# Conv-output projection moved into the seven-product pipelined scheme, with new placement of activation tiles and accumulators

A Trainium2 kernel in Tile, reviewed for correctness before it was run.

## The reference

~~~python
import jax, jax.numpy as jnp
from jax import lax
import numpy as np
D_MODEL = 2048
BATCH = 1
SEQ = 512
DEPTH = 1
CONV_WIDTH = D_MODEL // 2
CONV_K = 3
HEAD_DIM = 128
ATTN_WIDTH = D_MODEL // 2
N_HEADS = ATTN_WIDTH // HEAD_DIM
D_FF = 4 * D_MODEL
BLOCK_Q = 128
EPS = 1e-6
SPLIT_SIZES = (CONV_WIDTH, CONV_WIDTH, CONV_WIDTH,
               ATTN_WIDTH, ATTN_WIDTH, ATTN_WIDTH,
               N_HEADS, D_MODEL, D_MODEL)
IN_COLS = sum(SPLIT_SIZES)
SPLIT_POINTS = tuple(int(v) for v in np.cumsum(SPLIT_SIZES)[:-1])
kernel_name = "hybrid_conv_fox_gated_block"
def rmsnorm(x, g):
    xf = x.astype(jnp.float32)
    y = xf * lax.rsqrt(jnp.mean(xf * xf, axis=-1, keepdims=True) + EPS)
    return (y * g.astype(jnp.float32)).astype(x.dtype)
def causal_dwconv(u, w):
    s = u.shape[1]
    up = jnp.pad(u, ((0, 0), (CONV_K - 1, 0), (0, 0)))
    y = w[0] * up[:, 0:s, :]
    for j in range(1, CONV_K):
        y = y + w[j] * up[:, j:j + s, :]
    return y
def forgetting_attention(q, k, v, log_f):
    b, s, h, d = q.shape
    nb = s // BLOCK_Q
    c = jnp.cumsum(log_f, axis=1).transpose(0, 2, 1)
    qh = q.transpose(0, 2, 1, 3)
    kh = k.transpose(0, 2, 1, 3)
    vh = v.transpose(0, 2, 1, 3)
    scale = float(d) ** -0.5
    q_blocks = qh.reshape(b, h, nb, BLOCK_Q, d).transpose(2, 0, 1, 3, 4)
    c_blocks = c.reshape(b, h, nb, BLOCK_Q).transpose(2, 0, 1, 3)
    k_pos = jnp.arange(s)
    def one_block(args):
        qb, cb, i = args
        logits = jnp.einsum('bhqd,bhkd->bhqk', qb, kh).astype(jnp.float32) * scale
        logits = logits + cb[..., :, None] - c[..., None, :]
        q_pos = i * BLOCK_Q + jnp.arange(BLOCK_Q)
        causal = k_pos[None, :] <= q_pos[:, None]
        logits = jnp.where(causal, logits, -jnp.inf)
        p = jax.nn.softmax(logits, axis=-1)
        return jnp.einsum('bhqk,bhkd->bhqd', p.astype(vh.dtype), vh)
    out = lax.map(one_block, (q_blocks, c_blocks, jnp.arange(nb)))
    return out.transpose(1, 0, 3, 2, 4).reshape(b, s, h * d)
def setup_inputs(seed: int = 0) -> dict:
    key = jax.random.key(seed)
    ks = jax.random.split(key, 14)
    nrm = jax.random.normal
    x = nrm(ks[0], (BATCH, SEQ, D_MODEL), jnp.float32)
    g_mix = 1.0 + 0.02 * nrm(ks[1], (DEPTH, D_MODEL), jnp.float32)
    w_in = nrm(ks[2], (DEPTH, D_MODEL, IN_COLS), jnp.float32) * D_MODEL ** -0.5
    b_f = 2.0 + 0.5 * nrm(ks[3], (DEPTH, N_HEADS), jnp.float32)
    b_gate = 0.02 * nrm(ks[4], (DEPTH, 2 * D_MODEL), jnp.float32)
    conv_w = nrm(ks[5], (DEPTH, CONV_K, CONV_WIDTH), jnp.float32) * CONV_K ** -0.5
    w_conv_out = nrm(ks[6], (DEPTH, CONV_WIDTH, D_MODEL), jnp.float32) * CONV_WIDTH ** -0.5
    w_attn_out = nrm(ks[7], (DEPTH, ATTN_WIDTH, D_MODEL), jnp.float32) * ATTN_WIDTH ** -0.5
    w_mix_out = nrm(ks[8], (DEPTH, D_MODEL, D_MODEL), jnp.float32) * D_MODEL ** -0.5
    g_mlp = 1.0 + 0.02 * nrm(ks[9], (DEPTH, D_MODEL), jnp.float32)
    w_ff1 = nrm(ks[10], (DEPTH, D_MODEL, D_FF), jnp.float32) * D_MODEL ** -0.5
    w_ff2 = nrm(ks[11], (DEPTH, D_FF, D_MODEL), jnp.float32) * D_FF ** -0.5
    g_final = 1.0 + 0.02 * nrm(ks[12], (D_MODEL,), jnp.float32)
    return {"x": x, "g_mix": g_mix, "w_in": w_in, "b_f": b_f, "b_gate": b_gate,
            "conv_w": conv_w, "w_conv_out": w_conv_out, "w_attn_out": w_attn_out,
            "w_mix_out": w_mix_out, "g_mlp": g_mlp, "w_ff1": w_ff1, "w_ff2": w_ff2,
            "g_final": g_final}
def reference(x, g_mix, w_in, b_f, b_gate, conv_w, w_conv_out, w_attn_out,
              w_mix_out, g_mlp, w_ff1, w_ff2, g_final):
    b, s, _ = x.shape
    for l in range(DEPTH):
        h = rmsnorm(x, g_mix[l])
        z = jnp.einsum('bsd,dc->bsc', h, w_in[l])
        cb, cc, cv, q, k, v, f_logit, gate_c, gate_a = jnp.split(z, SPLIT_POINTS, axis=-1)
        conv_y = cb * causal_dwconv(cc * cv, conv_w[l])
        conv_branch = jnp.einsum('bsc,cd->bsd', conv_y, w_conv_out[l])
        log_f = jax.nn.log_sigmoid(f_logit.astype(jnp.float32) + b_f[l].astype(jnp.float32))
        attn = forgetting_attention(q.reshape(b, s, N_HEADS, HEAD_DIM),
                                    k.reshape(b, s, N_HEADS, HEAD_DIM),
                                    v.reshape(b, s, N_HEADS, HEAD_DIM), log_f)
        attn_branch = jnp.einsum('bsc,cd->bsd', attn, w_attn_out[l])
        gc = jax.nn.sigmoid(gate_c + b_gate[l, :D_MODEL])
        ga = jax.nn.sigmoid(gate_a + b_gate[l, D_MODEL:])
        merged = gc * conv_branch + ga * attn_branch
        x = x + jnp.einsum('bsd,de->bse', merged, w_mix_out[l])
        h = rmsnorm(x, g_mlp[l])
        u = jnp.square(jax.nn.relu(jnp.einsum('bsd,df->bsf', h, w_ff1[l])))
        x = x + jnp.einsum('bsf,fd->bsd', u, w_ff2[l])
    return rmsnorm(x, g_final)
_drawn_inputs = setup_inputs
def setup_inputs(seed=0):
    import zlib
    import numpy as np
    out = dict(_drawn_inputs(seed))
    spreads = {}
    factors = {'g_mix': 2.867, 'b_gate': 8.0, 'g_mlp': 11.716, 'g_final': 8.474}
    for name, (base, spread) in spreads.items():
        noise = np.random.default_rng([zlib.crc32(name.encode()), seed]).standard_normal(out[name].shape)
        drawn = base * np.exp(spread * noise) if base else spread * noise
        out[name] = __import__('jax').numpy.asarray(drawn.astype(out[name].dtype))
    for name, factor in factors.items():
        out[name] = (out[name] * factor).astype(out[name].dtype)
    return out
~~~

## The kernel before

This version passed the check below.

Parts that the change does not touch are left out, as marked.

~~~python
from contextlib import ExitStack
import concourse.bass as bass
import concourse.tile as tile
from concourse import mybir
from concourse._compat import with_exitstack
from concourse.masks import make_identity
F32 = mybir.dt.float32
F32R = mybir.dt.float32r
BF16 = mybir.dt.bfloat16
AF = mybir.ActivationFunctionType
ALU = mybir.AluOpType
AX = mybir.AxisListType
P = 128
S = 512
D = 2048
KT = D // P
NT = S // P
HS = S // 2
CW = D // 2
CT = CW // P
AW = D // 2
NH = AW // P
DFF = 4 * D
EPS = 1e-6
NEG = -1.0e30
COL_K, COL_Q = 3 * CW + AW, 3 * CW
COL_AV = 3 * CW + 2 * AW
COL_F = COL_AV + AW
COL_GC = COL_F + NH
COL_GA = COL_GC + D
VW = AW // 4
V1W = (AW // 2 + NH) // 2
QSCALE = float(P) ** -0.5
WBUF, SHIFT, PAD = 33 * 64, 16, 16
ORDER = ("A11", "A12", "S4", "S2", "S3", "S1", "A22")
SUMS = ((1, 2), (3, 4))
DIRECT = ((1, 0), (1, 1), (1, 2))
LATER = ((0, 2), (3, 3))
PLACE = {"A11": 0, "A12": 1, "S4": 2, "S2": 3, "S1": 4, "S3": 5, "A22": 6}
@with_exitstack
def tile_hybrid_block(ctx: ExitStack, tc, x, g_mix, w_in, b_f, b_gate, conv_w, w_conv_out,
                      w_attn_out, w_mix_out, g_mlp, w_ff1, w_ff2, g_final, out):
    nc = tc.nc
    x, out = x[0], out[0]
    w_in, w_conv_out, w_attn_out, w_mix_out = w_in[0], w_conv_out[0], w_attn_out[0], w_mix_out[0]
    w_ff1, w_ff2 = w_ff1[0], w_ff2[0]
    const = ctx.enter_context(tc.tile_pool(name="const", bufs=1))
    stat = ctx.enter_context(tc.tile_pool(name="stat", bufs=2))
    main = ctx.enter_context(tc.tile_pool(name="main", bufs=1))
    pp = ExitStack()
    psum = pp.enter_context(tc.tile_pool(name="psum", bufs=1, space=bass.MemoryType.PSUM, reuse_waits="tile"))
    dram = ctx.enter_context(tc.tile_pool(name="dram", bufs=1, space=bass.MemoryType.DRAM))
    def phase(name):
        return tc.tile_pool(name=name, bufs=1, reuse_waits="tile")
    def bank(i, name):
        return psum.tile([P, S], F32, tag=f"p{i}", name=name)
    def pair(i, dt, name):
        return main.tile([P, 2, D], dt, tag=f"t{i}", name=name)
    def otile(shape, name, dt=F32):
        return main.tile(shape, dt, tag="o", name=name, bufs=5)
    v_d = dram.tile([NT, P, AW], F32, name="v_d")
    kq_d = dram.tile([2, NH, P, S], F32, name="kq_d")
    z_d = dram.tile([3, CT, P, S], F32, name="z_d")
    g_d = dram.tile([2, KT, P, S], F32, name="g_d")
    y_d = dram.tile([CT, P, S], F32, name="y_d")
    a_d = dram.tile([CT, P, S], F32, name="a_d")
    x1_d = dram.tile([NT, P, D], F32, name="x1_d")
    s_d = [dram.tile([P, 2, 4, 7, HS], F32, name=f"s_d{i}") for i in range(DFF // 1024)]
    warm = const.tile([P, 1], F32, name="warm")
    nc.vector.memset(warm, 0.0)
    nc.scalar.activation(out=warm, in_=warm, func=AF.Square)
    ident = const.tile([P, P], F32, name="ident")
    make_identity(nc, ident)
    mhalf = const.tile([P, 1], F32, name="mhalf")
    nc.gpsimd.memset(mhalf, -0.5)
    NV = 4 * KT + 3 * CT
    cols = const.tile([P, NV], F32, name="cols")
    bf = const.tile([P, NH], F32, name="bf")
    fl = const.tile([P, NT, NH], F32, name="fl")
    gmixT, gmlpT = cols[:, 0:KT], cols[:, KT:2 * KT]
    bgT = cols[:, 2 * KT:4 * KT]
    cwT = cols[:, 4 * KT:]
    def split(src, hi, lo):
        nc.scalar.activation(out=hi, in_=src, func=AF.Copy)
        nc.vector.tensor_tensor(out=lo, in0=src, in1=hi.bitcast(F32), op=ALU.subtract)
    def sub(out, a, b):
        nc.vector.tensor_tensor(out=out, in0=a, in1=b, op=ALU.subtract)
    def add(out, a, b):
        nc.vector.tensor_tensor(out=out, in0=a, in1=b, op=ALU.add)
    def parts(shape, at=0):
        q, w = shape[1:]
        return tuple(main.tile([P, WBUF], F32R, tag=tag, name=tag, bufs=2)[:, at:at + q * w]
                     .rearrange("p (q c) -> p q c", q=q) for tag in ("th", "tl"))
    otile([P, 2, V1W], "lay")
    for i in range(4):
        main.tile([P, KT // 2, V1W], F32, tag=f"x{i}", name="lay")
    main.tile([P, PAD], F32, tag="pad", name="lay")
    parts([P, 4, S])
    for i in range(7):
        pair(i, F32, "lay")
    for i in range(8):
        bank(i, "lay")
    def mm_cols(ps, Sx, hi, lo, first, extra=None, late=0):
        ps = ps[0].rearrange("p (j s) -> p j s", j=2)
        nq = hi.shape[1]
        for qs in (range(nq - late), range(nq - late, nq)):
            for part, q in [(part, q) for part in range(2) for q in qs]:
                Sh, Sl = Sx(q)
                if extra == "first" and part == 0 and q == 0:
                    nc.tensor.matmul(ps[:, 0, :192], hi[:, q, :P], Sh[:, :192], start=True, stop=False,
                                     skip_group_check=True)
                elif extra and extra != "first" and part == 0:
                    extra(q, Sh, hi[:, q, :])
                for j in range(2):
                    o, js = ps[:, j, :], slice(j * P, (j + 1) * P)
# ... lines 116 to 119 left out
                    else:
                        nc.tensor.matmul(o, lo[:, q, js], Sh, start=False, stop=q == nq - 1, skip_group_check=True)
    def mm_rows(ps, Sx, hi, lo, first):
        nq, w = hi.shape[1], hi.shape[2]
        nb = Sx(0)[0].shape[-1] // P
        outs = [ps[b][:, :w] if len(ps) == nb else ps[0][:, b * w:(b + 1) * w] for b in range(nb)]
        blocks = [slice(b * P, (b + 1) * P) for b in range(nb)]
        for part in range(2):
            for q in range(nq):
# ... lines 129 to 135 left out
                else:
                    for o, ts in zip(outs, blocks):
                        nc.tensor.matmul(o, Sh[:, ts], lo[:, q, :], start=False, stop=q == nq - 1,
                                         skip_group_check=True)
    def mm_blocks(ps, Sx, hi, lo, first, blocks=(0, 1)):
        for b in blocks:
            ts = slice(b * P, (b + 1) * P)
            mm_rows((ps[b],), lambda q: tuple(e[:, ts] for e in Sx(q)), hi, lo, first)
    def moving(t):
        return lambda q: (t[:, 0, q, :], t[:, 1, q, :])
    free = [0, 1, 2, 3]
    class Pipe:
        def __init__(self):
            self.cur = self.last = self.old = None
            self.todo, self.n, self.visits = {}, 0, []
        def fill(self, wait, work):
            self.todo.setdefault(self.n + wait, []).append(work)
        def drain(self):
            for n in sorted(self.todo):
                for work in self.todo.pop(n):
                    work()
        def step(self, p=None, sub=None, after=None, early=None, guest=False):
            last, cur, old = self.last, self.cur, self.old
            self.last, self.old = cur, last
            if early:
                last.evict()
                early(p)
            visit = self.visits.pop(0) if guest and self.visits else None
            if visit:
                p.high()
                visit.first()
            if sub:
                sub()
            if p:
                p.split()
            if visit:
                visit.second()
            if after:
                after()
            if last and not early:
                last.evict()
            if old:
                old.finish()
            for work in self.todo.pop(self.n, ()):
                work()
            if cur:
# ... lines 182 to 187 left out
    pipe = Pipe()
    class Product:
        def __init__(self, mm, ps, first, move, src, shape, shift, extra=None):
            self.mm, self.ps, self.first, self.move, self.src = mm, ps, first, move, src
            self.shape, self.shift, self.more = shape, shift, extra if isinstance(extra, tuple) else (extra,) if extra else ()
            self.hi, self.evict, self.finish = None, lambda: None, lambda: None
        def high(self):
            self.hi, self.lo = parts(self.shape, self.shift)
            nc.scalar.activation(out=self.hi, in_=self.src, func=AF.Copy)
        def split(self):
            if self.hi is None:
                self.high()
            sub(self.lo, self.src, self.hi.bitcast(F32))
        def go(self):
            self.mm(self.ps(), self.move, self.hi, self.lo, self.first, *self.more)
    class Group:
        order = ((0, 0), (1, 0), (1, 1), (0, 1))
        def __init__(self, view, c1, c2, w, ST, mm, banks, put, scale=1.0, extra={}):
            self.extra = extra
            self.view, self.cs, self.w, self.ST, self.mm, self.banks = view, (c1, c2), w, ST, mm, banks
            self.put, self.scale, self.at, self.X, self.A = put, scale, {}, {}, {}
        def load(self, i, j):
            t = main.tile([P, KT // 2, self.w], F32, tag=f"x{free[0]}", name=f"x{i}{j}")
            self.at[i, j] = free.pop(0)
            c = self.cs[j]
            src = self.view[:, c:c + self.w].rearrange("(q two p) c -> two p q c", two=2, p=P)
            nc.sync.dma_start(out=t, in_=src[i])
            self.X[i, j] = t
        def acc(self, which):
            def ps():
                if which not in self.A:
                    self.A[which] = [bank(i, which) for i in self.banks["abcd".index(which)]]
                return self.A[which]
            return ps
        def product(self, n, ij, which, first):
            return Product(self.mm, self.acc(which), first, self.ST(n), self.X[ij], [P, KT // 2, self.w],
                           SHIFT if self.w == HS else 0, self.extra.get(n))
        def snap(self, which, scale=1.0):
            s, ps = otile([P, 2, self.w], "o"), self.A[which]
            if len(ps) == 1:
                nc.scalar.activation(out=s, in_=ps[0][:, :2 * self.w].rearrange("p (b c) -> p b c", b=2), func=AF.Copy,
                                     scale=scale)
            else:
                for b in range(2):
                    nc.scalar.activation(out=s[:, b, :], in_=ps[b][:, :self.w], func=AF.Copy, scale=scale)
            return s
        def plus(self, s, which, scale=1.0):
            ps = self.A[which]
            if len(ps) == 1:
                pairs = [(s, ps[0][:, :2 * self.w].rearrange("p (b c) -> p b c", b=2))]
            else:
                pairs = [(s[:, b, :], ps[b][:, :self.w]) for b in range(2)]
            for o, p in pairs:
                if scale == 1.0:
                    add(o, p, o)
                else:
                    nc.vector.scalar_tensor_tensor(out=o, in0=p, scalar=scale, in1=o, op0=ALU.mult, op1=ALU.add)
        def done(self, *ij):
            free.append(self.at.pop(ij))
            self.X.pop(ij)
        def begin(self, keep=False, late=False):
            r = self.r = {}
            for ij in ((0, 0), (1, 0)):
                if ij not in self.at:
                    self.load(*ij)
            p = self.product("A11", (0, 0), "a", True)
            def evict():
                r["s1"] = self.snap("a")
            p.evict = evict
            pipe.step(p, guest=True)
            p = self.product("A12", (1, 0), "b", True)
            p.evict = lambda: self.plus(r["s1"], "b")
            p.finish = lambda: self.put(0, 0, r["s1"])
            if keep and not late:
                for ij in ((1, 1), (0, 1)):
                    if ij not in self.at:
                        self.load(*ij)
                self.turns = self.turned()
            else:
                self.turns = None
            pipe.step(p, after=next(self.turns) if self.turns else None)
            if not keep:
                self.done(0, 0)
                self.done(1, 0)
        def turned(self, two=False):
            x00, x01, x10, x11 = (self.X[ij] for ij in ((0, 0), (0, 1), (1, 0), (1, 1)))
            def both():
                sub(x01, x11, x01)
                add(x00, x00, x01)
            if two:
                yield both
            else:
                yield lambda: sub(x01, x11, x01)
                yield lambda: add(x00, x00, x01)
            yield lambda: sub(x10, x10, x00)
            yield lambda: sub(x11, x11, x00)
            yield None
            yield None
        def rest(self, ahead=None, hook=lambda n: None):
            r = self.r
            for ij in ((1, 1), (0, 1), (0, 0), (1, 0)):
                if ij not in self.at:
                    self.load(*ij)
            turns = self.turns or self.turned(True)
            def fetch():
                if ahead:
                    ahead.load(*ahead.order[len(ahead.at)])
            def s3():
                r["d1"] = self.snap("d", self.scale)
            def s2():
                r["s2"] = self.snap("a")
            def s1():
                r["s4"] = self.snap("a", self.scale)
                add(r["d1"], r["d1"], r["s4"])
                self.plus(r["s4"], "c", self.scale)
            def put1():
                self.put(1, 1, r["d1"])
                self.put(0, 1, r["s4"])
            pipe.step(self.product("S4", (1, 1), "c", True), after=next(turns), guest=True)
            hook("S4")
            p = self.product("S3", (0, 1), "d", True)
            p.evict = s3
            pipe.step(p, after=next(turns))
            hook("S3")
            self.done(0, 1)
            fetch()
            p = self.product("S2", (0, 0), "a", False)
            p.evict = s2
            pipe.step(p, after=next(turns), guest=True)
            hook("S2")
            p = self.product("A22", (1, 0), "d", False)
            p.evict, p.finish = lambda: self.plus(r["s2"], "d"), lambda: self.put(1, 0, r["s2"])
            pipe.step(p, after=next(turns), guest=True)
            self.done(0, 0)
            fetch()
            self.done(1, 0)
            fetch()
            hook("A22")
            p = self.product("S1", (1, 1), "a", False)
            p.evict, p.finish = s1, put1
            pipe.step(p, guest=True)
            self.done(1, 1)
            fetch()
            hook("S1")
    def chain(groups, ahead=None, hook=lambda n: None):
        for g, after in zip(groups, groups[1:] + [None]):
            if "a" not in g.A:
                g.begin(True)
            g.rest(*((after,) if after else (ahead, hook)))
    def manual():
        E = mybir.EngineType
        return tc.manual_schedule(engines={E.PE, E.DVE, E.Activation, E.Pool, E.SP})
    def eights(t, w=S):
        return tuple(t[:, e].rearrange("p (k s) -> p k s", s=w) for e in range(2))
    def wchunk(view, k0, c0, slot):
        raw = main.tile([P, 4, S], F32, tag=f"x{slot}", name="raw")
        nc.sync.dma_start(out=raw, in_=view[k0 * P:(k0 + 4) * P, c0:c0 + S].rearrange("(q p) c -> p q c", p=P))
        hi, lo = parts([P, 4, S])
        split(raw, hi, lo)
        return hi, lo
    turns = [0]
    def slot(slots):
        turns[0] += 1
        return slots[turns[0] % len(slots)]
    def gemm_t(view, kt, c0, act, banks, consume, slots=(0, 3, 2)):
        ps = [bank(i, "pt") for i in banks]
        for k0 in range(0, kt, 4):
# ... lines 355 to 361 left out
        for j in range(4):
            consume(j, ps[j])
    def mm3(ps, xh, xl, hi, lo, first, last):
        nc.tensor.matmul(ps, xh, hi, start=first, stop=False)
        nc.tensor.matmul(ps, xh, lo, start=False, stop=False)
        nc.tensor.matmul(ps, xl, hi, start=False, stop=last)
    def gemm_n(view, kt, c0, act, banks, consume, toks=range(NT), slots=(0, 3, 2), between={}):
        ps = {t: bank(i, "pn") for t, i in zip(toks, banks)}
        for k0 in range(0, kt, 4):
            hi, lo = wchunk(view, k0, c0, slot(slots))
            for q in range(4):
                k = k0 + q
                A = {t: act(k, t) for t in toks}
# ... lines 375 to 380 left out
    def rstd_of(part):
        n = part.shape[1] if len(part.shape) == 3 else 1
        v, r = (stat.tile([P, 2], F32, tag=name, name=name)[:, :n] for name in ("v", "r"))
        nc.vector.tensor_reduce(out=v, in_=part, axis=AX.X, op=ALU.add)
        nc.gpsimd.tensor_tensor(out=r, in0=v, in1=mhalf.to_broadcast([P, n]) if n > 1 else mhalf, op=ALU.pow)
        return r
    def square_part(src, part, junk):
        nc.scalar.activation(out=junk, in_=src, func=AF.Square, scale=D ** -0.5, accum_out=part)
    class Quarters:
        def __init__(self, ph, gT):
# ... lines 391 to 395 left out
            self.h2 = self.quad(ph.tile([P, 2, D], F32, tag="h", name="h2"))
            self.H = {(0, 0): self.h1[:, 1], (1, 0): self.h1[:, 0], (0, 1): self.h2[:, 1], (1, 1): self.h2[:, 0]}
        def moving(self, n):
            return moving(self.ST[n])
        def quad(self, t):
            return t.rearrange("p e (q s) -> p e q s", q=KT // 2)
        def tiles(self, n):
            self.ST[n] = self.quad(pair(PLACE[n], F32R, n))
        def put(self, n, src, ts=slice(0, HS)):
            split(src[:, :, ts], self.ST[n][:, 0, :, ts], self.ST[n][:, 1, :, ts])
        def block(self, xt, part, t):
            r = rstd_of(part)
            i, ts = t // 2, slice(t % 2 * P, (t % 2 + 1) * P)
            dg = const.tile([P, P], F32, tag="dg", name="dg", bufs=2)
# ... lines 410 to 425 left out
        def sums(self):
            H = self.H
# ... lines 428 to 438 left out
    for t in range(NT):
# ... lines 440 to 444 left out
        if t == 0:
            rows = main.tile([NV, P], F32, tag="x3", name="rows")
# ... lines 447 to 455 left out
    ss1 = const.tile([P, NT, 5], F32, name="ss1")
# ... lines 457 to 470 left out
    def store_v(c0, w):
        def put(i, j, v):
            c = c0 + j * w
            n = min(w, AW - c)
# ... lines 475 to 478 left out
    def store_kq(hp):
        def put(i, j, v):
            nc.gpsimd.dma_start(out=kq_d[j, 2 * hp:2 * hp + 2, :, i * HS:(i + 1) * HS].rearrange("b p c -> p b c"), in_=v)
        return put
    cV = COL_AV + AW // 2
    gV1 = Group(w_in, cV, cV + V1W, V1W, Q1.moving, mm_rows, ((0, 1), (2, 3), (6, 7), (4, 5)), store_v(AW // 2, V1W))
    gV0 = Group(w_in, COL_AV, COL_AV + VW, VW, Q1.moving, mm_rows, ((4,), (3,), (6,), (7,)), store_v(0, VW))
    def kq(hp, banks):
        return Group(w_in, COL_K + hp * HS, COL_Q + hp * HS, HS, Q1.moving, mm_cols, banks, store_kq(hp), QSCALE,
                     extra={"S3": "first", "S4": "first"} if hp == 0 else {"S3": "first"})
# ... lines 489 to 499 left out
    def at(name, tag, shape=None, dt=F32):
        return pb.tile(shape or [P, S], dt, tag=tag, name=name, bufs=1 + (tag == "vv"))
    TAGS = ("kT", "qT", "vv", "p", "pt", "vv")
# ... lines 503 to 508 left out
    identb = const.tile([P, P], BF16, name="identb")
    nc.vector.tensor_copy(identb, ident)
    maskb = const.tile([P, P], BF16, name="maskb")
# ... lines 512 to 514 left out
    cparts = pb.tile([96, S], BF16, name="cparts")
    nc.gpsimd.memset(cparts, 0.0)
    sel = pb.tile([96, NH, P], BF16, name="sel")
# ... lines 518 to 521 left out
    fa, lf = const.tile([P, NT, NH], F32, name="fa"), const.tile([P, NT, NH], F32, name="lf")
    cn = const.tile([P, NT, NH], F32, name="cn")
# ... lines 524 to 529 left out
    class Visit:
        def __init__(self, first, second=lambda: None):
            self.first, self.second = first, second
    made = {}
# ... lines 534 to 552 left out
    ROWS = ((0, 1), (2,), (3,))
    class Rows:
        def __init__(self, h, rows):
            self.h, self.at, self.n = h, [], 0
            for qi in rows:
# ... lines 558 to 573 left out
        def weigh(self):
            self.p, self.sm, bias = at("p", "p"), [], []
            for qi, c in self.at:
                nm = stat.tile([P, 1], F32, tag="nm", name="nm")
                nc.vector.tensor_reduce(out=nm, in_=self.sc[:, c:c + (qi + 1) * P], axis=AX.X, op=ALU.max, negate=True)
                bias.append(stat.tile([P, 1], F32, tag="bias", name="bias"))
                c_q = cn[:, qi, self.h:self.h + 1]
                nc.vector.scalar_tensor_tensor(out=bias[-1], in0=nm, scalar=c_q, in1=c_q, op0=ALU.subtract, op1=ALU.add)
            for (qi, c), b in zip(self.at, bias):
                self.sm.append(stat.tile([P, 1], F32, tag="sm", name="sm"))
                cs = slice(c, c + (qi + 1) * P)
                nc.scalar.activation(out=self.p[:, cs], in_=self.sc[:, cs], func=AF.Exp, bias=b, accum_out=self.sm[-1])
        def normed(self):
            for (qi, c), sm in zip(self.at, self.sm):
                rs = stat.tile([P, 1], F32, tag="rs", name="rs")
# ... lines 589 to 598 left out
        def out(self):
            if self.at[0][0] == 0:
                made["o"] = bank(4, "o")
            for qi, c in self.at:
                for ki in range(qi + 1):
                    nc.tensor.matmul(made["o"][:, qi * P:(qi + 1) * P], made["vv", self.h][:, ki, :],
                                     self.pt[:, c + ki * P:c + (ki + 1) * P], start=(ki == 0), stop=(ki == qi))
        def stored(self):
            ov = otile([P, S], "ov")
            nc.scalar.activation(out=ov, in_=made["o"], func=AF.Copy)
            nc.gpsimd.dma_start(out=a_d[self.h], in_=ov)
    rows = [Rows(h, r) for h in range(NH) for r in ROWS]
    def visit(i):
        def of(k):
            return rows[k] if 0 <= k < len(rows) else None
        a, b, c = of(i - 2), of(i - 1), of(i)
        def first():
# ... lines 616 to 623 left out
            if c:
                c.weigh()
            if a and a.at[-1][0] == NT - 1:
                a.stored()
            if c and c.at[-1][0] == NT - 1 and i + 1 < len(rows):
                rows[i + 1].fetch()
        return Visit(first, c.normed if c else lambda: None)
    def put_z(g):
        def put(i, j, v):
            f = 4 * (g % 2) + 2 * j
            nc.gpsimd.dma_start(out=z_d[g // 2, f:f + 2, :, i * HS:(i + 1) * HS].rearrange("b p c -> p b c"), in_=v)
        return put
    def put_g(f):
        def put(i, j, v):
            for b in range(2):
                k = j * KT + f + b
                nc.scalar.activation(out=v[:, b, :], in_=v[:, b, :], func=AF.Sigmoid, bias=bgT[:, k:k + 1])
            nc.gpsimd.dma_start(out=g_d[j, f:f + 2, :, i * HS:(i + 1) * HS].rearrange("b p c -> p b c"), in_=v)
        return put
    class Conv:
        def __init__(self, f):
            self.f = f
        def fetch(self):
            self.cv, self.cc, self.cb = (at(n, n) for n in ("kT", "qT", "vv"))
            for k, t in enumerate((self.cb, self.cc, self.cv)):
                nc.gpsimd.dma_start(out=t, in_=z_d[k, self.f])
        def first(self):
            u, y = self.u, self.y = at("u", "p", [P, S + 2]), at("y", "pt")
            nc.gpsimd.memset(u[:, 0:2], 0.0)
            nc.vector.tensor_tensor(out=u[:, 2:], in0=self.cv, in1=self.cc, op=ALU.mult)
            nc.vector.tensor_scalar(out=y, in0=u[:, 0:S], scalar1=self.tap(0), scalar2=None, op0=ALU.mult)
        def tap(self, i):
            return cwT[:, i * CT + self.f:i * CT + self.f + 1]
        def second(self):
            for i in (1, 2):
                nc.vector.scalar_tensor_tensor(out=self.y, in0=self.u[:, i:S + i], scalar=self.tap(i), in1=self.y,
                                               op0=ALU.mult, op1=ALU.add)
            nc.vector.tensor_tensor(out=self.y, in0=self.cb, in1=self.y, op=ALU.mult)
            nc.gpsimd.dma_start(out=y_d[self.f], in_=self.y)
    def apart(i):
        spare = bank(i, "spare")
        def extra(q, Sh, h):
            if q == 4:
                nc.tensor.matmul(spare[:, :192], h[:, :P], Sh[:, :192], start=True, stop=True)
        return {"S4": extra}
    def projected(n, c1, c2, put):
        return Group(w_in, c1, c2, HS, Q1.moving, mm_cols, steady(n) if n < 13 else ((6,), (7,), (4,), (5,)), put,
                     extra={"A11": "first"} if n < 2 else {})
    zs = [projected(n, g * S, g * S + HS, put_z(g)) for n, g in enumerate((4, 2, 0, 5, 3, 1))]
    gates = [projected(len(zs) + n, COL_GC + f * P, COL_GA + f * P, put_g(f)) for n, f in enumerate(range(0, KT, 2))]
    convs = [Conv(f) for f in range(CT)]
    acts = {}
    def raws():
        for src, tags in ((y_d, (0, 1)), (a_d, (2, 3))):
            for i in range(2):
                for k in range(4):
                    yield src, tags[i], 4 * i + k
    todo = list(enumerate(raws()))
    def take(n):
        for e, (src, tag, k) in [todo.pop(0) for _ in range(min(n, len(todo)))]:
            if tag not in acts:
                acts[tag] = eights(pair(tag, F32R, "act"))
            raw = at("raw", TAGS[e % len(TAGS)])
            nc.gpsimd.dma_start(out=raw, in_=src[k])
            hi, lo = acts[tag]
            pipe.fill(1, lambda raw=raw, hi=hi, lo=lo, k=k: split(raw, hi[:, k % 4, :], lo[:, k % 4, :]))
    def during(g):
        def first_z(n):
            if n == "S4":
                pipe.fill(0, log_forget)
                rows[0].fetch()
            elif n == "S3":
                pipe.visits += [Visit(summed), Visit(parted)] + [visit(i) for i in range(len(rows) + 2)]
        def gate(n):
            i = gates.index(g)
            if i < CT // 2 and n in ("S4", "S1"):
                job = convs[2 * i + (n == "S1")]
                job.fetch()
                pipe.fill(2, job.first)
                pipe.fill(3, job.second)
            if g is gates[-1] and n != "S4":
                take({"S3": 3, "S2": 3, "A22": 4, "S1": 4}[n])
        return first_z if g is zs[0] else gate if g in gates else lambda n: None
    seq = heads + [gV1] + zs + gates
    with manual():
        for g, after in zip(seq, seq[1:] + [None]):
            if "a" not in g.A:
                g.begin(True)
            g.rest(after, during(g))
        take(2)
        pipe.end()
        pipe.drain()
    def acted(*tags):
        return lambda k: tuple(e[:, k % 4, :] for e in acts[tags[k // 4]])
    yact, aact = acted(0, 1), acted(2, 3)
    ph.close()
    ph = ExitStack()
    pc_ = ph.enter_context(phase("pc"))
    M = {}
    M[0, 0], M[0, 1], M[1, 0] = (eights(pair(i, F32R, "m"), HS) for i in (4, 5, 6))
    M[1, 1] = eights(pc_.tile([P, 2, D], F32R, tag="h", name="m"), HS)
    for c in range(4):
        held = main.tile([P, 4, S], F32, tag="x1", name="held")
        def gate(k, j, c=c):
            t = otile([P, S], "gt")
            nc.sync.dma_start(out=t, in_=g_d[k, 4 * c + j])
            return t
        def cons_cv(j, ps, held=held, gate=gate):
            g = gate(0, j)
            nc.vector.tensor_tensor(out=held[:, j, :], in0=ps, in1=g, op=ALU.mult)
        def cons_at(j, ps, held=held, gate=gate, c=c):
            g = gate(1, j)
            nc.vector.tensor_tensor(out=g, in0=ps, in1=g, op=ALU.mult)
            add(g, g, held[:, j, :])
            k = 4 * c + j
            for p in range(2):
                hi, lo = M[p, k // 8]
                split(g[:, p * HS:(p + 1) * HS], hi[:, k % 8, :], lo[:, k % 8, :])
        gemm_t(w_conv_out, CT, c * S, yact, range(4), cons_cv)
        gemm_t(w_attn_out, CT, c * S, aact, range(4, 8), cons_at)
    ss2 = const.tile([P, NT, 5], F32, name="ss2")
    nc.vector.memset(ss2[:, :, 4:5], EPS)
    def rows_block(*at):
        t = main.tile([P, 2, 2, S], F32, tag="x1", name="x1")
        for e, (i, c) in enumerate(at):
            nc.gpsimd.dma_start(out=t[:, e], in_=x[i * HS:(i + 1) * HS, c * S:(c + 1) * S].rearrange(
                "(t p) c -> p t c", p=P))
            X1[i, c] = t[:, e]
    def mact(k, t):
        hi, lo = M[t // 2, k // 8]
        ts = slice(t % 2 * P, (t % 2 + 1) * P)
        return hi[:, k % 8, ts], lo[:, k % 8, ts]
    def add_into(c):
        def f(t, ps):
            xs = X1[t // 2, c][:, t % 2, :]
            add(xs, ps, xs)
            square_part(xs, ss2[:, t, c:c + 1], ps)
            if t % 2:
                i = t // 2
                nc.gpsimd.dma_start(out=x1_d[2 * i:2 * i + 2, :, c * S:(c + 1) * S].rearrange("t p c -> p t c"),
                                    in_=X1[i, c])
        return f
    class Blocks:
        def __init__(self):
            self.T, self.at, self.F = {}, {}, {}
            for k, names in enumerate((("A11", "A12"), ("S4", "S3"), ("S2", "A22"))):
                self.piece(k, [(n, c) for n in names for c in (0, 1)])
            self.piece(3, [("S1", 0), ("S1", 1), ("A22", 2), ("A22", 3)])
        def piece(self, k, names):
            t = main.tile([P, 4, 2, 2, HS], F32R, tag=f"t{k}", name="ST")
            self.T[k] = t
            for e, name in enumerate(names):
                self.at[name] = (k, e)
        def moving(self, n):
            def f(q):
                k, e = self.at[n, q // 2]
                return self.T[k][:, e, 0, q % 2, :], self.T[k][:, e, 1, q % 2, :]
            return f
        def put(self, name, c, src):
            k, e = self.at[name, c]
            split(src, self.T[k][:, e, 0], self.T[k][:, e, 1])
        def turn(self, i, c, banks=(6, 7)):
            self.F[i, c] = [bank(b, "ptr").rearrange("p (two s) -> p two s", two=2) for b in banks]
            for q, pt in enumerate(self.F[i, c]):
                for par in range(2):
                    k = 2 * q + par
                    for t in range(2):
                        nc.tensor.transpose(pt[:, par, t * P:(t + 1) * P], X1[i, c][:, t, k * P:(k + 1) * P], ident)
        def gained(self, i, c):
            up, down = otile([P, 2, HS], "up"), otile([P, 2, HS], "down")
# ... lines 794 to 864 left out
    common, turned = const.tile([P, 1], F32, name="common"), const.tile([P, NT], F32, name="turned")
    ms, ones = const.tile([P, NT], F32, name="ms"), const.tile([P, P], F32, tag="dg", name="ones", bufs=2)
# ... lines 867 to 874 left out
    def factors(pt):
        mean, back = (const.tile([P, 1], F32, name=n) for n in ("mean", "back"))
# ... lines 877 to 882 left out
    def put_u(g):
# ... lines 884 to 886 left out
        def sums(j):
            r = at[j] = pf.tile([P, 7, HS], F32, tag="r", name="r")
# ... lines 889 to 899 left out
        def store(j):
            r = at[j]
            h = pf.tile([P, 7, HS], F32R, tag="rh", name="rh")
# ... lines 903 to 907 left out
        def put(i, j, v):
            nc.scalar.activation(out=v, in_=v, func=AF.Relu, scale=common)
            quarters[i, j] = v
            if (i, j) == (0, 0):
                c = pf.tile([P, 2, HS], F32, tag="c", name="c")
# ... lines 913 to 918 left out
    def opening(q, Sh, h):
        if q == 0:
            nc.tensor.matmul(bank(1, "spare")[:, :192], h[:, :P], Sh[:, :192], start=True, stop=True)
        elif q == KT // 2 - 1:
            Q2.turn(1, 3)
    def ff1(g, banks):
        return Group(w_ff1, g * S, g * S + HS, HS, Q2.moving, mm_cols, banks, put_u(g),
                     extra={"A11": opening, "S4": (None, 2), "S3": "first"}
# ... lines 927 to 937 left out
    US = ((4, ("A11", "A12")), (0, ("S2", "S3")), (1, ("S1", "A22")), (2, ("S4",)))
    NSEG, NW = DFF // 1024, 1024
    sums_of = [{} for _ in range(NSEG)]
    def load_sums(seg, k):
# ... lines 942 to 944 left out
        t = main.tile([P, 2, 4, len(names), HS], F32R, tag=f"t{place}", name="us")
# ... lines 946 to 958 left out
    def residual(i, c):
        old = late["pl"].tile([P, 2, S], F32, tag="old", name="old", bufs=2)
# ... lines 961 to 963 left out
    def load_gain():
        ph.close()
        late["pl"] = pg.enter_context(phase("pl"))
        late["gf"] = late["pl"].tile([P, D], F32, tag="h", name="gf")
        nc.gpsimd.dma_start(out=late["gf"], in_=g_final.partition_broadcast(P))
    class Unit:
        order = ((0, 0), (1, 0), (0, 1), (1, 1))
        def __init__(self, seg, cg):
            self.seg, self.cg, self.at, self.X, self.A, self.u = seg, cg, {}, {}, {}, None
            self.end = seg == NSEG - 1
            self.final = self.end and cg == 1
        def load(self, i, j):
            self.at[i, j] = free.pop(0)
            t = self.X[i, j] = main.tile([P, 4, S], F32, tag=f"x{self.at[i, j]}", name=f"y{i}{j}")
            c = NW * self.cg + S * j
            src = w_ff2[self.seg * 1024:(self.seg + 1) * 1024, c:c + S].rearrange("(q two p) c -> two p q c", two=2, p=P)
            nc.sync.dma_start(out=t, in_=src[i])
        def done(self, *ij):
            free.append(self.at.pop(ij))
        def acc(self, which):
            def ps():
                if which == "b":
# ... lines 986 to 991 left out
            return ps
        def product(self, n, src, which, first, *outs):
            p = Product(mm_rows, self.acc(which), first,
                        lambda q: sums_of[self.seg][n](q), src, [P, 4, S], 0)
# ... lines 996 to 1000 left out
            return p
        def into(self, i, j, e, which, end):
            c, t = 2 * self.cg + j, 2 * i + e
            xs = x1[t][:, c * S:(c + 1) * S]
# ... lines 1005 to 1019 left out
        def run(self, ahead, hook):
# ... lines 1021 to 1035 left out
            if u is None:
                u = main.tile([P, 2, 4, S], F32, tag="t5", name="t2")
# ... lines 1038 to 1057 left out
            ahead.u = u
        def close(self):
            X, u = self.X, self.u
            pipe.step(self.product("A11", X[0, 0], "a", True, (0, 0, False)), self.minus(X[0, 1], X[1, 1], X[0, 1]))
# ... lines 1062 to 1117 left out
    LOADS = ("S4", "S1")
# ... lines 1119 to 1136 left out
    ss3 = const.tile([P, NT, 6], F32, name="ss3")
# ... lines 1138 to 1163 left out
_INS = ['x', 'g_mix', 'w_in', 'b_f', 'b_gate', 'conv_w', 'w_conv_out', 'w_attn_out', 'w_mix_out', 'g_mlp',
        'w_ff1', 'w_ff2', 'g_final']
_OUTS = [((1, 512, 2048), 'float32')]
def kernel(**inputs):
# ... lines 1168 to 1174 left out
    for name in _INS:
        a = _np.ascontiguousarray(inputs[name])
        arrays[f"in_{name}_dram"] = a
        args.append(nc.dram_tensor(f"in_{name}_dram", a.shape, _mybir.dt.from_np(a.dtype), kind="ExternalInput").ap())
    for i, (shape, dtype) in enumerate(_OUTS):
        dt = _mybir.dt.from_np(_np.dtype(dtype))
        args.append(nc.dram_tensor(f"out_{i}_dram", shape, dt, kind="ExternalOutput").ap())
# ... lines 1182 to 1187 left out
~~~

## The change

The projection by `w_conv_out` used to be a plain tiled product after the pipelined section. It becomes four more `Group`s at the end of `seq`, each using seven half-size products instead of eight. The convolution now stores the seven left operands (A11, A12, A22 and the four sums) in `y_d`, and they are read back and split into hi/lo tiles as the last gate group releases its own. `PLACE` is reordered so that slots come free in the order needed, and the results stay in SBUF in `held` until the attention projection merges them with the gates.

~~~diff
--- before.py
+++ after.py
@@ -35,9 +35,11 @@
 ORDER = ("A11", "A12", "S4", "S2", "S3", "S1", "A22")
 SUMS = ((1, 2), (3, 4))
 DIRECT = ((1, 0), (1, 1), (1, 2))
 LATER = ((0, 2), (3, 3))
-PLACE = {"A11": 0, "A12": 1, "S4": 2, "S2": 3, "S1": 4, "S3": 5, "A22": 6}
+PLACE = {"A11": 4, "A12": 5, "S4": 6, "S3": 2, "S2": 3, "A22": 1, "S1": 0}
+YORDER = ("A11", "A12", "S4", "S3", "S2", "A22", "S1")
+YSTORED = ("A11", "A12", "A22", "S1", "S3", "S2", "S4")
 @with_exitstack
 def tile_hybrid_block(ctx: ExitStack, tc, x, g_mix, w_in, b_f, b_gate, conv_w, w_conv_out,
                       w_attn_out, w_mix_out, g_mlp, w_ff1, w_ff2, g_final, out):
     nc = tc.nc
@@ -61,9 +63,9 @@
     v_d = dram.tile([NT, P, AW], F32, name="v_d")
     kq_d = dram.tile([2, NH, P, S], F32, name="kq_d")
     z_d = dram.tile([3, CT, P, S], F32, name="z_d")
     g_d = dram.tile([2, KT, P, S], F32, name="g_d")
-    y_d = dram.tile([CT, P, S], F32, name="y_d")
+    y_d = dram.tile([CT // 2, P, 7, HS], F32, name="y_d")
     a_d = dram.tile([CT, P, S], F32, name="a_d")
     x1_d = dram.tile([NT, P, D], F32, name="x1_d")
     s_d = [dram.tile([P, 2, 4, 7, HS], F32, name=f"s_d{i}") for i in range(DFF // 1024)]
     warm = const.tile([P, 1], F32, name="warm")
@@ -201,14 +203,14 @@
         def go(self):
             self.mm(self.ps(), self.move, self.hi, self.lo, self.first, *self.more)
     class Group:
         order = ((0, 0), (1, 0), (1, 1), (0, 1))
-        def __init__(self, view, c1, c2, w, ST, mm, banks, put, scale=1.0, extra={}):
-            self.extra = extra
+        def __init__(self, view, c1, c2, w, ST, mm, banks, put, scale=1.0, extra={}, nq=KT // 2, spot=None):
+            self.extra, self.nq, self.spot = extra, nq, spot
             self.view, self.cs, self.w, self.ST, self.mm, self.banks = view, (c1, c2), w, ST, mm, banks
             self.put, self.scale, self.at, self.X, self.A = put, scale, {}, {}, {}
         def load(self, i, j):
-            t = main.tile([P, KT // 2, self.w], F32, tag=f"x{free[0]}", name=f"x{i}{j}")
+            t = main.tile([P, self.nq, self.w], F32, tag=f"x{free[0]}", name=f"x{i}{j}")
             self.at[i, j] = free.pop(0)
             c = self.cs[j]
             src = self.view[:, c:c + self.w].rearrange("(q two p) c -> two p q c", two=2, p=P)
             nc.sync.dma_start(out=t, in_=src[i])
@@ -219,12 +221,12 @@
                     self.A[which] = [bank(i, which) for i in self.banks["abcd".index(which)]]
                 return self.A[which]
             return ps
         def product(self, n, ij, which, first):
-            return Product(self.mm, self.acc(which), first, self.ST(n), self.X[ij], [P, KT // 2, self.w],
+            return Product(self.mm, self.acc(which), first, self.ST(n), self.X[ij], [P, self.nq, self.w],
                            SHIFT if self.w == HS else 0, self.extra.get(n))
-        def snap(self, which, scale=1.0):
-            s, ps = otile([P, 2, self.w], "o"), self.A[which]
+        def snap(self, which, ij, scale=1.0):
+            s, ps = self.spot(*ij) if self.spot else otile([P, 2, self.w], "o"), self.A[which]
             if len(ps) == 1:
                 nc.scalar.activation(out=s, in_=ps[0][:, :2 * self.w].rearrange("p (b c) -> p b c", b=2), func=AF.Copy,
                                      scale=scale)
             else:
@@ -251,9 +253,9 @@
                 if ij not in self.at:
                     self.load(*ij)
             p = self.product("A11", (0, 0), "a", True)
             def evict():
-                r["s1"] = self.snap("a")
+                r["s1"] = self.snap("a", (0, 0))
             p.evict = evict
             pipe.step(p, guest=True)
             p = self.product("A12", (1, 0), "b", True)
             p.evict = lambda: self.plus(r["s1"], "b")
@@ -292,13 +294,13 @@
             def fetch():
                 if ahead:
                     ahead.load(*ahead.order[len(ahead.at)])
             def s3():
-                r["d1"] = self.snap("d", self.scale)
+                r["d1"] = self.snap("d", (1, 1), self.scale)
             def s2():
-                r["s2"] = self.snap("a")
+                r["s2"] = self.snap("a", (1, 0))
             def s1():
-                r["s4"] = self.snap("a", self.scale)
+                r["s4"] = self.snap("a", (0, 1), self.scale)
                 add(r["d1"], r["d1"], r["s4"])
                 self.plus(r["s4"], "c", self.scale)
             def put1():
                 self.put(1, 1, r["d1"])
@@ -647,20 +649,36 @@
             self.cv, self.cc, self.cb = (at(n, n) for n in ("kT", "qT", "vv"))
             for k, t in enumerate((self.cb, self.cc, self.cv)):
                 nc.gpsimd.dma_start(out=t, in_=z_d[k, self.f])
         def first(self):
-            u, y = self.u, self.y = at("u", "p", [P, S + 2]), at("y", "pt")
+            u = self.u = at("u", "p", [P, S + 2])
             nc.gpsimd.memset(u[:, 0:2], 0.0)
             nc.vector.tensor_tensor(out=u[:, 2:], in0=self.cv, in1=self.cc, op=ALU.mult)
+            y = self.y = otile([P, S], "y") if self.f % 2 else at("y", "pt")
             nc.vector.tensor_scalar(out=y, in0=u[:, 0:S], scalar1=self.tap(0), scalar2=None, op0=ALU.mult)
         def tap(self, i):
             return cwT[:, i * CT + self.f:i * CT + self.f + 1]
         def second(self):
             for i in (1, 2):
                 nc.vector.scalar_tensor_tensor(out=self.y, in0=self.u[:, i:S + i], scalar=self.tap(i), in1=self.y,
                                                op0=ALU.mult, op1=ALU.add)
             nc.vector.tensor_tensor(out=self.y, in0=self.cb, in1=self.y, op=ALU.mult)
-            nc.gpsimd.dma_start(out=y_d[self.f], in_=self.y)
+            if self.f % 2 == 0:
+                self.keep(0, self.y[:, :HS])
+            else:
+                self.keep(1, self.y)
+        def keep(self, n, src):
+            k = src.shape[-1] // HS
+            nc.gpsimd.dma_start(out=y_d[self.f // 2][:, n:n + k, :], in_=src.rearrange("p (k s) -> p k s", s=HS))
+        def third(self, even):
+            (a11, a21), (a12, a22) = ((t[:, :HS], t[:, HS:]) for t in (even.y, self.y))
+            s1, s2 = otile([P, S], "s1"), otile([P, S], "s2")
+            add(s1[:, :HS], a21, a22)
+            sub(s1[:, HS:], a11, a21)
+            sub(s2[:, :HS], s1[:, :HS], a11)
+            sub(s2[:, HS:], a12, s2[:, :HS])
+            self.keep(3, s1)
+            self.keep(5, s2)
     def apart(i):
         spare = bank(i, "spare")
         def extra(q, Sh, h):
             if q == 4:
@@ -671,23 +689,47 @@
                      extra={"A11": "first"} if n < 2 else {})
     zs = [projected(n, g * S, g * S + HS, put_z(g)) for n, g in enumerate((4, 2, 0, 5, 3, 1))]
     gates = [projected(len(zs) + n, COL_GC + f * P, COL_GA + f * P, put_g(f)) for n, f in enumerate(range(0, KT, 2))]
     convs = [Conv(f) for f in range(CT)]
-    acts = {}
+    acts, held, later = {}, {}, {}
+    def y_tile(n):
+        e = YORDER.index(n)
+        if (e // 2,) not in acts:
+            t = pair(4 + e // 2, F32R, "act") if e < 6 else later["pc"].tile([P, 2, D], F32R, tag="h", name="act")
+            acts[e // 2,] = t.rearrange("p e (h q s) -> p e h q s", h=2, q=CT // 2)
+        return acts[e // 2,][:, e % 2]
+    def y_moving(n):
+        return lambda q: moving(y_tile(n))(q)
+    def spot(c):
+        def place(i, j):
+            if c // 2 not in held:
+                held[c // 2] = pair(1 - c // 2, F32, "held").rearrange("p e (j s) -> p e j s", s=S)
+            return held[c // 2][:, c % 2, 2 * j:2 * j + 2, i * HS:(i + 1) * HS]
+        return place
+    outs = [Group(w_conv_out, c * S, c * S + HS, HS, y_moving, mm_cols,
+                  tuple((i + 4 * (c % 2),) for i in (2, 3, 0, 1)), lambda *_: None, nq=CT // 2, spot=spot(c))
+            for c in range(4)]
     def raws():
-        for src, tags in ((y_d, (0, 1)), (a_d, (2, 3))):
-            for i in range(2):
-                for k in range(4):
-                    yield src, tags[i], 4 * i + k
+        for n in YORDER:
+            for h in range(2):
+                yield (lambda n=n, h=h: y_d[2 * h:2 * h + 2, :, YSTORED.index(n), :].rearrange("q p c -> p q c"),
+                       lambda n=n, h=h: [y_tile(n)[:, e, 2 * h:2 * h + 2, :] for e in range(2)], 2)
+        for k in range(CT):
+            yield lambda k=k: a_d[k].unsqueeze(1), lambda k=k: [e[:, k % 4:k % 4 + 1, :] for e in a_tile(2 + k // 4)], 1
+    def a_tile(tag):
+        if tag not in acts:
+            acts[tag] = eights(pair(tag, F32R, "act"))
+        return acts[tag]
     todo = list(enumerate(raws()))
     def take(n):
-        for e, (src, tag, k) in [todo.pop(0) for _ in range(min(n, len(todo)))]:
-            if tag not in acts:
-                acts[tag] = eights(pair(tag, F32R, "act"))
-            raw = at("raw", TAGS[e % len(TAGS)])
-            nc.gpsimd.dma_start(out=raw, in_=src[k])
-            hi, lo = acts[tag]
-            pipe.fill(1, lambda raw=raw, hi=hi, lo=lo, k=k: split(raw, hi[:, k % 4, :], lo[:, k % 4, :]))
+        for e, (src, to, k) in [todo.pop(0) for _ in range(min(n, len(todo)))]:
+            raw = otile([P, S], "raw") if later else at("raw", TAGS[e % len(TAGS)])
+            raw = raw.rearrange("p (k s) -> p k s", k=k)
+            nc.gpsimd.dma_start(out=raw, in_=src())
+            pipe.fill(1, lambda raw=raw, to=to: split(raw, *to()))
+    def phases():
+        ph.close()
+        later["pc"] = pq.enter_context(phase("pc"))
     def during(g):
         def first_z(n):
             if n == "S4":
                 pipe.fill(0, log_forget)
@@ -700,48 +742,50 @@
                 job = convs[2 * i + (n == "S1")]
                 job.fetch()
                 pipe.fill(2, job.first)
                 pipe.fill(3, job.second)
-            if g is gates[-1] and n != "S4":
-                take({"S3": 3, "S2": 3, "A22": 4, "S1": 4}[n])
-        return first_z if g is zs[0] else gate if g in gates else lambda n: None
-    seq = heads + [gV1] + zs + gates
+                if n == "S1":
+                    pipe.fill(4, lambda: job.third(convs[2 * i]))
+            if g is gates[-1]:
+                take({"S4": 2, "S3": 2, "S2": 3, "A22": 3, "S1": 2}[n])
+        def out(n):
+            if g is outs[0]:
+                if n == "S4":
+                    phases()
+                    take(2)
+            else:
+                take(n in ("S4", "S2", "S1"))
+        return first_z if g is zs[0] else gate if g in gates else out if g in outs else lambda n: None
+    pq = ExitStack()
+    seq = heads + [gV1] + zs + gates + outs
     with manual():
         for g, after in zip(seq, seq[1:] + [None]):
             if "a" not in g.A:
                 g.begin(True)
             g.rest(after, during(g))
-        take(2)
         pipe.end()
         pipe.drain()
     def acted(*tags):
         return lambda k: tuple(e[:, k % 4, :] for e in acts[tags[k // 4]])
-    yact, aact = acted(0, 1), acted(2, 3)
-    ph.close()
-    ph = ExitStack()
-    pc_ = ph.enter_context(phase("pc"))
+    aact, ph, pc_ = acted(2, 3), pq, later["pc"]
     M = {}
     M[0, 0], M[0, 1], M[1, 0] = (eights(pair(i, F32R, "m"), HS) for i in (4, 5, 6))
     M[1, 1] = eights(pc_.tile([P, 2, D], F32R, tag="h", name="m"), HS)
     for c in range(4):
-        held = main.tile([P, 4, S], F32, tag="x1", name="held")
         def gate(k, j, c=c):
             t = otile([P, S], "gt")
             nc.sync.dma_start(out=t, in_=g_d[k, 4 * c + j])
             return t
-        def cons_cv(j, ps, held=held, gate=gate):
-            g = gate(0, j)
-            nc.vector.tensor_tensor(out=held[:, j, :], in0=ps, in1=g, op=ALU.mult)
-        def cons_at(j, ps, held=held, gate=gate, c=c):
-            g = gate(1, j)
+        def cons_at(j, ps, gate=gate, c=c):
+            g, h = gate(1, j), gate(0, j)
+            nc.vector.tensor_tensor(out=h, in0=held[c // 2][:, c % 2, j, :], in1=h, op=ALU.mult)
             nc.vector.tensor_tensor(out=g, in0=ps, in1=g, op=ALU.mult)
-            add(g, g, held[:, j, :])
+            add(g, g, h)
             k = 4 * c + j
             for p in range(2):
                 hi, lo = M[p, k // 8]
                 split(g[:, p * HS:(p + 1) * HS], hi[:, k % 8, :], lo[:, k % 8, :])
-        gemm_t(w_conv_out, CT, c * S, yact, range(4), cons_cv)
-        gemm_t(w_attn_out, CT, c * S, aact, range(4, 8), cons_at)
+        gemm_t(w_attn_out, CT, c * S, aact, range(4 * (c % 2), 4 * (c % 2) + 4), cons_at)
     ss2 = const.tile([P, NT, 5], F32, name="ss2")
     nc.vector.memset(ss2[:, :, 4:5], EPS)
     def rows_block(*at):
         t = main.tile([P, 2, 2, S], F32, tag="x1", name="x1")
~~~

## The check

The check is the build for the chip, then a run in the instruction-level simulator with its race detector on. The run must end, and the outputs must be finite and agree with the reference within bounds. The ways it can end:

A. it passes
B. a data race: two accesses to the same memory (SBUF, PSUM or DRAM) that nothing orders, a PSUM bank conflict among them
C. a semaphore race: a wait that different increments can meet, or an increment or clear that is not ordered with a wait and can change what the wait sees
D. deadlock or hang: instructions wait on each other for ever, whether the build finds the cycle, the simulator stops, or the run times out
E. NaN or inf turns up in an output or on the way
F. wrong values: finite, but they differ from the reference by more than the check allows
G. a read of memory that was never written or still holds another tile's data, or an access out of bounds
H. the build refuses the kernel: no space, an operand or instruction that the hardware rules do not allow, or a check of the builder such as low-precision accumulation
I. the chip stops the program with an error

## The review, before the run

Step numbering: in `Pipe.step`, a product is split in its own step, multiplied in the next and evicted in the one after. A hook's `fill(w)` runs w+1 steps later, assuming the hidden tail of `step` advances `n` by one. Call the last gate group's steps 0–6 and `outs[0]`'s 7–13.

**Slot reuse t4–t6.** The old tiles are last read by PE at step 1 (A11, t4), 2 (A12, t5) and 3 (S4, t6). The new tiles are first written at steps 4, 6 and 7. Items 0–11 are split at steps 4, 4, 5, 5, 6, 6, 6, 7, 7, 7, 8, 8. Their consumers run at steps 8 (A11), 9 (A12), 10 (S4), 11 (S3), 12 (S2) and 13 (A22). S1 is split at step 11 and consumed at 14. Every wait points backwards.

**t0–t3.** `held[0]` takes t1 at step 9, after the old A22's last read at step 6. `held[1]` takes t0 only in `outs[2]`. The attention tiles take t2 and t3 from `outs[1]` on. Eight attention items fit the nine takes.

**Raw tiles.** `TAGS[e % 6]` repeats a tag only after the previous split; `vv` has two buffers. The last `pb` raw is split at step 8. `phases()` closes `ph` after step 9, so no pending work names a closed pool. `raw` then comes from `otile`.

**`otile`, five buffers.** With convolutions, one gate period allocates s1, y, conv s1, conv s2, d1, s2, s4. Under rotation each allocation waits on the fifth before it:
- s2 on s1, put at step 4;
- s4 on y, read at step 4;
- the next conv s1 (step 11) on d1, put at step 9;
- the next conv s2 (step 11) on s2, put at step 8;
- the next d1 (step 12) on s4, put at step 9.

No allocation waits on a later instruction of its own queue.

**Even `y`.** It lives in `pt` from step 5 to `third` at step 11. The next even `first` is at step 12. `job` and `i` are locals of each `gate(n)` call, so the `fill(4, lambda: ...)` binding is right.

**Algebra.** `third` forms S1=a21+a22, S3=a11−a21, S2=S1−a11 and S4=a12−S2. Storage at 0, 1–2, 3–4, 5–6 matches `YSTORED`. The weight view `(q two p)` makes `two` the K-tile parity, matching `f // 2` and `f % 2`. `spot(i, j)` indices agree with the four results, and `cons_at` reads feature `4c+j` the same way.

**Shapes.** h=2, q=4 gives s=256. `nq=4` fits the x tags and `WBUF`. The size-1 axis on `a_d[k]` matches the rearranged raw.

**PSUM.** `outs` alternate banks 0–3 and 4–7. The last gate group uses 4–7 and is evicted by step 8, while `outs[1]` first writes there at step 15. Attention starts on 0–3.

**Free list.** One group rotates the four x slots by a 4-cycle. Four extra groups restore the order.

**Uninitialised reads.** All seven `y_d` pieces and all of `held` are written. The unused half of the `h` tile is never read.

**Numerics.** Gates and FF1 already use this scheme with the same hi/lo split. The sums add only a few roundings.

**Least trust: `PLACE` at the start of the kernel.** The elided lines of `Quarters.__init__` and the x load may use pairs by number. If `h1` or the x tiles sit in a fixed t4–t6, early A11, A12 or S4 writes would wait on them, which could become a slot cycle. Nothing shown does this, and the visible `tiles` goes through `PLACE`. Closing and opening a pool under manual order is the second doubt; `load_gain` swaps pools in a similar way.

Chances: A 0.71, B 0.03, C 0.01, D 0.10, E 0.01, F 0.05, G 0.03, H 0.05, I 0.01.

Forecast: A

## The result

The version passed the check.

## An earlier try

An earlier version of this change deadlocked:

~~~text
DeadlockException: Deadlock detected!
Tile qT_6479 (needed by I-6482, InstDMACopy from kernel.py::651) is waiting for a slot of tag 'qT' (without tag= or offset=, a tile's tag is its name) of pool 'pb' (bufs=1); all of that tag's slots are held by y_6427.
Tile x11_6671 (needed by I-6672, InstDMACopy from kernel.py::216) is waiting for a slot of tag 'x0' of pool 'main' (bufs=1); all of that tag's slots are held by x10_6227.
Tile th_6739 (needed by I-6741, InstActivation from kernel.py::198) is waiting for a slot of tag 'th' (without tag= or offset=, a tile's tag is its name) of pool 'main' (bufs=2); all of that tag's slots are held by th_6610, th_6673.
If the tiles on a line above must be live at the same time, raise bufs= for their tag or give some of them another tag.
  line 1226, in kernel: with _tile.TileContext(nc) as tc:
~~~

From that version to this one:

~~~diff
--- before.py
+++ after.py
@@ -647,37 +647,37 @@
             self.f = f
         def fetch(self):
             self.cv, self.cc, self.cb = (at(n, n) for n in ("kT", "qT", "vv"))
             for k, t in enumerate((self.cb, self.cc, self.cv)):
                 nc.gpsimd.dma_start(out=t, in_=z_d[k, self.f])
         def first(self):
             u = self.u = at("u", "p", [P, S + 2])
             nc.gpsimd.memset(u[:, 0:2], 0.0)
             nc.vector.tensor_tensor(out=u[:, 2:], in0=self.cv, in1=self.cc, op=ALU.mult)
-            y = self.y = at("y", ("pt", "qT")[self.f % 2])
+            y = self.y = otile([P, S], "y") if self.f % 2 else at("y", "pt")
             nc.vector.tensor_scalar(out=y, in0=u[:, 0:S], scalar1=self.tap(0), scalar2=None, op0=ALU.mult)
         def tap(self, i):
             return cwT[:, i * CT + self.f:i * CT + self.f + 1]
         def second(self):
             for i in (1, 2):
                 nc.vector.scalar_tensor_tensor(out=self.y, in0=self.u[:, i:S + i], scalar=self.tap(i), in1=self.y,
                                                op0=ALU.mult, op1=ALU.add)
             nc.vector.tensor_tensor(out=self.y, in0=self.cb, in1=self.y, op=ALU.mult)
             if self.f % 2 == 0:
                 self.keep(0, self.y[:, :HS])
             else:
                 self.keep(1, self.y)
         def keep(self, n, src):
             k = src.shape[-1] // HS
             nc.gpsimd.dma_start(out=y_d[self.f // 2][:, n:n + k, :], in_=src.rearrange("p (k s) -> p k s", s=HS))
         def third(self, even):
             (a11, a21), (a12, a22) = ((t[:, :HS], t[:, HS:]) for t in (even.y, self.y))
-            s1, s2 = at("s1", "kT"), at("s2", "p")
+            s1, s2 = otile([P, S], "s1"), otile([P, S], "s2")
             add(s1[:, :HS], a21, a22)
             sub(s1[:, HS:], a11, a21)
             sub(s2[:, :HS], s1[:, :HS], a11)
             sub(s2[:, HS:], a12, s2[:, :HS])
             self.keep(3, s1)
             self.keep(5, s2)
     def apart(i):
         spare = bank(i, "spare")
         def extra(q, Sh, h):
@@ -688,19 +688,19 @@
         return Group(w_in, c1, c2, HS, Q1.moving, mm_cols, steady(n) if n < 13 else ((6,), (7,), (4,), (5,)), put,
                      extra={"A11": "first"} if n < 2 else {})
     zs = [projected(n, g * S, g * S + HS, put_z(g)) for n, g in enumerate((4, 2, 0, 5, 3, 1))]
     gates = [projected(len(zs) + n, COL_GC + f * P, COL_GA + f * P, put_g(f)) for n, f in enumerate(range(0, KT, 2))]
     convs = [Conv(f) for f in range(CT)]
     acts, held, later = {}, {}, {}
     def y_tile(n):
         e = YORDER.index(n)
         if (e // 2,) not in acts:
-            t = pair(4 + e // 2, F32R, "act") if e < 6 else later["pc"].tile([P, 1, D], F32R, tag="h", name="act")
+            t = pair(4 + e // 2, F32R, "act") if e < 6 else later["pc"].tile([P, 2, D], F32R, tag="h", name="act")
             acts[e // 2,] = t.rearrange("p e (h q s) -> p e h q s", h=2, q=CT // 2)
         return acts[e // 2,][:, e % 2]
     def y_moving(n):
         return lambda q: moving(y_tile(n))(q)
     def spot(c):
         def place(i, j):
             if c // 2 not in held:
                 held[c // 2] = pair(1 - c // 2, F32, "held").rearrange("p e (j s) -> p e j s", s=S)
             return held[c // 2][:, c % 2, 2 * j:2 * j + 2, i * HS:(i + 1) * HS]
~~~

## Why

The count takes the hidden tail of `step` as advancing `n` by one, and each listed engine as keeping code order. Call the first of two consecutive gate groups steps 0–6 and the next 7–13. A product is split at step k, multiplied at k+1, evicted at k+2 and finished at k+3.

**Convolution tiles; the earlier try decides.** There, odd convolutions used `at("y", ("pt", "qT")[self.f % 2])`. The job from the S1 hook runs `first` in step 9, `second` in step 10 and `third` in step 11. The holder, the odd `y`, is written in step 9. The waiter comes next in code: the S4 hook after step 9 fetches the next `cc`, also in `qT` with one buffer. The holder's readers come later still: `keep(1, self.y)` in step 10 is a DMA on the same gpsimd queue as the waiting fetch. So the fetch waits for a tile whose reader sits behind it; the first line of the message names the wait (`qT` held by `y_6427`), and the queue order is from the code. The `x0` and `th` lines fit engines stalled behind it; that is inference.

The same try put the `s1` sum in `kT`. In code order, `cv` is fetched after step 9 and read by `first` in step 12, but the sum is written in step 11. The Vector engine would wait there on its own later instruction, a second cycle the message does not list. Moving only the odd `y` would have left it; not run.

**The replacement.** Odd `y` and both sums now rotate through tag `"o"` with `bufs=5`. The order per period is s1 (9), y (9), two sums (11), d1 (12), s2 (13), s4 (15). Under rotation every allocation waits on the fifth before it, whose last use comes earlier: for example s2 (13) on s1, put in step 11, and the sums of step 18 on d1 (put 16) and s2 (put 15).

**Even `y` in `pt`.** `third` reads it in step 11, and the next even `first` writes `pt` in step 12. `pipe.fill(6, ...)` instead of 4 would move `third` to step 13 and close a cycle on the Vector queue; not run.

**`PLACE`.** Count the last gate group as 0–6. The new A11 tile takes t4 in step 4, after the old A11's last read in step 1. With the old map t4 held the S1 operand, last read by the matmul in step 7; that matmul needs the weight hi half that the Scalar engine makes in step 6, behind its own write to t4 in step 4, which would wait for the matmul; not run.

**Counts of `take`.** The last gate group takes 2+2+3+3+2 = 12 items and `outs[0]` takes the last two of the 14. Those are split in step 11, and S1 is multiplied in step 14. One item fewer in the gate group would push the second half of S1 to `outs[1]`, after that matmul.

**Pool swap.** The last raw tile from `pb` is split in step 8; `phases()` runs after step 9.

**Not settled.** Why the `h` tile went from `[P, 1, D]` to `[P, 2, D]`: no run separates it from the tag changes. The pass does not show which moved tile was enough.

## On a chip

The simulator pass gives no chip timing. In `third`, `sub(s2[:, HS:], a12, s2[:, :HS])` reads what the Vector instruction just before it wrote; the Trainium skill's VectorE page says the pipeline drain alone does not make a same-engine read-after-write safe on silicon, and that a semaphore or one intervening Vector instruction removed the stale reads measured there. Whether the build places a wait there is not shown, and no chip run is shown.

## The review in hindsight

The forecast was right. What decided it was numbering the steps and checking five of the seven tag `"o"` allocations of a period against the fifth before each (the next s1 and the next odd `y`, which wait on the two sums stored in `third`, are not listed), together with "It lives in `pt` from step 5 to `third` at step 11. The next even `first` is at step 12." The earlier try failed over exactly this kind of lifetime.

There is a larger gap. The review never checked the fetch tags `kT`, `qT` and `vv` between successive convolutions, the very spot where the earlier try stalled. The missing line is short: odd `cv` and `cc` are read by `first` in step 9, before the next fetch after that step, and `cb`, read in step 10, is covered by the two `vv` buffers.

The place it trusted least, `PLACE` at the start of the kernel, proved harmless here; the tight lifetimes lay in `Conv`.

## What to carry to other kernels

When a deferred stage keeps a tile alive longer, list every later allocation of that tag up to the tile's last read, and check whether that read or its DMA sits behind the waiting instruction on the same queue, or depends through another engine on an instruction that does. Check each new tile separately: in the earlier try one borrowed tag was reported, while the count shows a second cycle behind it. For a spare rotating tag, check for every allocation that the tile it waits on has its last use, and whatever that use depends on, earlier in each engine's order.
